# A change to a kernel

A Trainium2 kernel in Tile. Each change is traced through the code before it is run; then its result is given, and at the end why.

## The inputs

From the reference program:

~~~python
D_MODEL = 1024
BATCH = 1
SEQ = 512
DEPTH = 1
NSA_HEADS = 8
NSA_KV_GROUPS = 2
NSA_HEAD_DIM = 64
CMP_LEN = 32
CMP_STRIDE = 16
CMP_HIDDEN = 256
SEL_BLOCK = 64
SEL_TOPK = 16
WINDOW = 512
MLA_HEADS = 8
MLA_NOPE = 64
MLA_ROPE = 32
MLA_V = 64
MLA_Q_RANK = 384
MLA_KV_RANK = 256
ROPE_THETA = 10000.0
D_FF = 4 * D_MODEL
Q_BLOCK = 128
EPS = 1e-6
FORCE_BONUS = 1000.0
NSA_HG = NSA_HEADS // NSA_KV_GROUPS
NSA_Q_DIM = NSA_HEADS * NSA_HEAD_DIM
NSA_KV_DIM = NSA_KV_GROUPS * NSA_HEAD_DIM
IN_SPLITS = (NSA_Q_DIM, NSA_KV_DIM, NSA_KV_DIM, NSA_KV_DIM, NSA_KV_DIM, NSA_KV_DIM, NSA_KV_DIM,
             3 * NSA_HEADS, MLA_Q_RANK, MLA_KV_RANK, MLA_ROPE, D_MODEL, D_MODEL)
IN_DIM = sum(IN_SPLITS)
MIX_WIDTH = D_MODEL
M_HEADS = 4
M_HEAD_DIM = (MIX_WIDTH // 2) // M_HEADS
M_WIDTH = M_HEADS * M_HEAD_DIM
CONV_WIDTH = 4
CHUNK = 64
D_HEADS = 4
D_HEAD_DIM = (MIX_WIDTH // 2) // (2 * D_HEADS)
D_WIDTH = D_HEADS * 2 * D_HEAD_DIM
P_HEADS = 8
N_KEYS = 128
P_TOPK = 16
def setup_inputs(seed=0):
    out = dict(first_inputs(seed))
    for name, value in second_inputs(seed + 1).items():
        if name != "x":
            out[name + "_2"] = value
    return out
def setup_inputs(seed=0):
    import zlib
    import numpy as np
    out = dict(_drawn_inputs(seed))
    spreads = {}
    factors = {'b_ada': 3.286,
     'g_mix': 4.855,
     'pe_ck': 8.0,
     'w_ck1': 2.669,
     'pe_cv': 6.224,
     'g_cq': 8.0,
     'g_ckv': 8.0,
     'ada_b_2': 3.416,
     'norm1_g_2': 8.0,
     'conv_b_2': 25.184,
     'mlstm_norm_g_2': 8.0,
     'lambda_q1_2': 3.866,
     'lambda_k1_2': 3.61,
     'lambda_q2_2': 4.738,
     'lambda_k2_2': 4.072,
     'diff_norm_g_2': 8.0,
     'norm2_g_2': 8.0,
     'peer_w_query_2': 3.432,
     'peer_sub_keys_2': 3.425,
     'peer_u_2': 3.867,
     'peer_v_2': 3.453,
     'final_g_2': 8.416}
    for name, (base, spread) in spreads.items():
        noise = np.random.default_rng([zlib.crc32(name.encode()), seed]).standard_normal(out[name].shape)
        drawn = base * np.exp(spread * noise) if base else spread * noise
        out[name] = __import__('jax').numpy.asarray(drawn.astype(out[name].dtype))
    for name, factor in factors.items():
        out[name] = (out[name] * factor).astype(out[name].dtype)
    return out
~~~

## The kernel

This version passes the check below. Parts that the changes do not touch are left out, as marked.

~~~python
import math
from contextlib import ExitStack
import numpy as np
import concourse.bacc as bacc
import concourse.bass as bass
import concourse.tile as tile
from concourse import mybir
# ... lines 8 to 13 stand in the diff
OP = mybir.AluOpType
AX = mybir.AxisListType.X
PSUM = bass.MemoryType.PSUM
DRAM = bass.MemoryType.DRAM
S = 512
D = 1024
KD = D // 128
NT = S // 128
EPS = 1e-6
BIG = 1e30
def host_constants():
    f = np.float32
    c = {}
    p = np.arange(128)
    c["ident"] = np.eye(128, dtype=f)
    kk = np.arange(512) - 384
    dist = p[:, None] - kk[None, :]
    c["negd"] = np.where(dist >= 0, -dist, -BIG).astype(f)
    c["cmask"] = np.where(dist >= 0, 0.0, -BIG).astype(f)
    inv = (10000.0 ** (-np.arange(16) / 16.0)).astype(f)
    ang = np.arange(S, dtype=f)[:, None] * inv[None, :]
    cos, sin = np.cos(ang).T.astype(f), np.sin(ang).T.astype(f)
    cc = np.concatenate([cos, cos], 0)
    ss = np.concatenate([-sin, sin], 0)
    c["qtab"] = np.concatenate([np.ones((64, S), f), cc, ss], 0).astype(f)
    c["ktab"] = np.concatenate([cc, cc, ss, ss], 0).astype(f)
    sel = np.zeros((128, 128), f)
    sel[p, 64 + p % 64] = 1.0
    c["sel"] = sel
    c["bdk"] = np.concatenate([np.repeat((p[:, None] // 64 == np.arange(2)[None, :]), 32, 1),
                               np.zeros((128, 32))], 1).astype(f)
    c["bdv"] = np.repeat((p[:, None] // 32 == np.arange(4)[None, :]), 64, 1).astype(f)
    slopes = 2.0 ** -(np.arange(8) + 1.0)
    qs = np.zeros((128, 4))
# ... lines 48 to 50 left out
    c["qs"] = qs.astype(f)
    t = np.arange(S).reshape(NT, 128)
    ce = 16 * np.arange(32) + 31
    dc = t[:, :, None] - ce[None, None, :]
    nd = np.where((dc >= 0) & (np.arange(32) < 31), -dc, -BIG)
    c["cnd"] = np.broadcast_to(nd.transpose(1, 0, 2)[:, :, None, :], (128, NT, 8, 32)).reshape(128, -1).astype(f)
    sl = np.zeros((8, 32))
    for j in range(4):
        for g in range(2):
            sl[2 * j + g] = slopes[4 * g + j]
    sel4 = np.zeros((128, 4, 128), f)
    for i in range(4):
# ... lines 63 to 68 stand in the diff
def pack(c, names):
    off, parts, o = {}, [], 0
    for n in names:
        off[n] = (o, c[n].shape[1])
        parts.append(c[n])
        o += c[n].shape[1]
    return np.ascontiguousarray(np.concatenate(parts, 1)), off
# ... lines 76 to 82 stand in the diff
V2 = [("ada_b_2", 48), ("c_2", 8), ("norm1_g_2", 8), ("norm2_g_2", 8), ("conv_w_2", 32), ("conv_b_2", 8), ("mlstm_norm_g_2", 4),
      ("diff_norm_g_2", 1)]
class K:
    def __init__(self, tc, A, offs, tap):
        self.tc, self.nc, self.A, self.offs, self.tap = tc, tc.nc, A, offs, tap
        self.es = ExitStack()
        self.n = 0
    def pool(self, name, bufs=1, side=None, space=None, es=None):
        kw = {}
        if space is not None:
            kw["space"] = space
        if side is not None:
            kw["side"] = side
        if space is None or space == PSUM:
            kw["reuse_waits"] = "tile"
        return (es or self.es).enter_context(self.tc.tile_pool(name=name, bufs=bufs, **kw))
    def base(self):
# ... lines 100 to 102 left out
        self.w_es = ExitStack()
# ... lines 104 to 106 left out
        self.psum("ps1", mm=3, sc=2, tp=2, av=1)
        self.dram = self.pool("dram", 1, space=DRAM)
        self.ident = self.const.tile([128, 128], FT, name="ident")
# ... lines 110 to 118 left out
        self.ps = self.pool(name, 1, space=PSUM, es=self.psum_es)
        self.banks = banks
    def bank(self, tag="mm"):
        return self.ps.tile([128, 512], FT, name=tag, tag=tag, bufs=self.banks[tag])
    def taps(self, name, ap, shape=None):
        if name in self.tap:
            t = self.tap[name]
            self.nc.sync.dma_start(t, ap)
# ... lines 127 to 136 left out
        ps = self.bank("tp")
# ... lines 138 to 141 left out
    def split(self, view, shape=None, tag="w", pool=None, bufs=None, hi_eng="act", lo_eng="dve"):
        nc = self.nc
        pool = pool or self.wsp
        shape = shape or list(view.shape)
        kw = {} if bufs is None else {"bufs": bufs}
        hi = pool.tile(shape, FR, name=tag + "h", tag=tag + "h", **kw)
        lo = pool.tile(shape, FR, name=tag + "l", tag=tag + "l", **kw)
        self.split_to(hi, lo, view, hi_eng, lo_eng)
        return hi, lo
    def split_to(self, hi, lo, view, hi_eng="act", lo_eng="dve"):
        nc = self.nc
        if hi_eng == "act":
            nc.scalar.copy(hi, view)
        elif hi_eng == "dve":
            nc.vector.tensor_copy(hi, view)
        else:
            nc.gpsimd.tensor_copy(hi, view)
        eng = nc.vector if lo_eng == "dve" else nc.gpsimd
        eng.tensor_tensor(lo, view, hi, OP.subtract)
    def mm3(self, out, a, b, first, last):
        nc = self.nc
        nc.tensor.matmul(out, a[0], b[0], start=first, stop=False)
        nc.tensor.matmul(out, a[0], b[1], start=False, stop=False)
        nc.tensor.matmul(out, a[1], b[0], start=False, stop=last)
    def wload(self, w, c0, n, kc=KD, k0=0):
        t = self.wraw.tile([128, 8, 256], FT, name="wraw", tag="wraw")
        v = t.rearrange("p a b -> p (a b)")[:, :kc * n].rearrange("p (k n) -> p k n", k=kc)
# ... lines 169 to 181 stand in the diff
        kc = unit[0].shape[1]
        for k in range(kc):
            self.mm3(ps, (unit[0][:, k, :], unit[1][:, k, :]), (rhs[0][:, k, :], rhs[1][:, k, :]),
                     k == 0, k == kc - 1)
        return ps
    def ada(self, w, bias, ccol, part, mod, pool):
        nc = self.nc
        acc = pool.tile([128, 2048], FT, name="adacc", tag="adacc", bufs=1)
        for k in range(KD):
            t = self.wraw.tile([128, 8, 256], FT, name="wraw", tag="wraw").rearrange("p a b -> p (a b)")
# ... lines 192 to 194 left out
            else:
                nc.vector.scalar_tensor_tensor(acc, t, ccol[:, k:k + 1], acc, op0=OP.mult, op1=OP.add)
        ps = self.bank("tp")
# ... lines 198 to 200 left out
        nc.vector.tensor_tensor(mod[:, part * 16:(part + 1) * 16], ps[:, :16],
                                bias[:, part * 16:(part + 1) * 16], OP.add)
    def rinv(self, ps, n, pool, name):
        nc = self.nc
        r = pool.tile([128, 512], FT, name=name, tag="rinv")
        nc.scalar.activation(r, ps, AF.Sqrt, bias=self.eps, scale=1.0 / n)
# ... lines 207 to 213 left out
        nc.tensor.matmul(ps, self.ones, sq, start=first, stop=last)
# ... lines 215 to 225 left out
def softmax_head(kk, pool, lhsT, rhs, T, bias, scale, sums):
    nc = kk.nc
    n = (T + 1) * 128
    sc = kk.bank("sc")
# ... lines 230 to 256 left out
def block1(kk, stop=None):
    nc, A, tc = kk.nc, kk.A, kk.tc
    ph = ExitStack()
    v1 = kk.vecs(V1, "v1")
    kk.v2 = kk.vecs(V2, "v2")
# ... lines 262 to 270 left out
        xr = xp.tile([128, NT, D], FT, name="xr")
# ... lines 272 to 285 left out
    onT = tuple(ao.tile([128, 4, S], FR, name="on" + n) for n in "hl")
    C = consts(ao, "consts2")
# ... lines 288 to 293 left out
    with ExitStack() as es:
        cp = kk.pool("cmp", 1, es=es)
        raw = kk.wload(win, 512, 256)
# ... lines 297 to 351 left out
    kz, vr = {}, {}
    for nm, c0 in (("s", 768), ("w", 1024)):
        raw = kk.wload(win, c0, 256)
        u = kk.wunit(raw[:, :, 0:128])
        ps = kk.projT(u, h)
# ... lines 357 to 362 left out
        ps = kk.projT(u, h)
        vt = npool.tile([128, S], FT, name="vt", tag="sneg", bufs=3)
        nc.scalar.copy(vt, ps)
        ps = kk.bank("tp")
        for t in range(NT):
            nc.tensor.transpose(ps[:, t * 128:(t + 1) * 128], vt[:, t * 128:(t + 1) * 128], kk.ident)
        v = npool.tile([128, NT, 128], FT, name="vr" + nm)
        nc.vector.tensor_copy(v, ps.rearrange("p (t n) -> p t n", t=NT))
        vr[nm] = v
    qp = []
# ... lines 373 to 385 left out
    raw = kk.wload(win, 1280, 128)
    ps = kk.projT(kk.wunit(raw), h)
    gT = npool.tile([32, S], FT, name="gT")
    nc.scalar.activation(gT, ps[:32, :], AF.Sigmoid)
    ps = kk.bank("tp")
# ... lines 391 to 395 left out
    for T in range(NT):
        q0 = T * 128
        o = npool.tile([128, S], FT, name="o", tag="o", bufs=2)
        sc = kk.bank("sc")
# ... lines 400 to 460 left out
    with ExitStack() as es:
# ... lines 462 to 467 left out
        for i in range(5):
# ... lines 469 to 471 left out
            raw, o = units[i]
# ... lines 473 to 481 left out
        ps = kk.projT(kk.wunit(wkr), h)
        kt = cp.tile([128, S], FT, name="kt", tag="sq", bufs=2)
        nc.vector.tensor_tensor(kt, ps, C["ktab"], OP.mult)
        ps = kk.bank("mm")
        nc.tensor.matmul(ps, C["sel"], kt, start=True, stop=True)
        nc.scalar.copy(krot[64:128, :], ps[64:128, :])
        for a, (lo, hi, g, n) in enumerate(((0, 3, v1["g_cq"], 384), (3, 5, v1["g_ckv"], 256))):
# ... lines 489 to 492 left out
        raw = kk.wload(A["w_uv"], 0, 512, kc=2)
        u = kk.wsp.tile([128, 8, 128], FR, name="wh", tag="wh").rearrange("p a b -> p (a b)").rearrange(
            "p (k n) -> p k n", k=2)
        l = kk.wsp.tile([128, 8, 128], FR, name="wl", tag="wl").rearrange("p a b -> p (a b)").rearrange(
            "p (k n) -> p k n", k=2)
# ... lines 498 to 520 left out
        ps = kk.projT(kk.wunit(e), (cT[0][:, 0:3, :], cT[1][:, 0:3, :]))
        qm = ap_.tile([128, S], FT, name="qm", tag="qm", bufs=2)
        nc.vector.tensor_tensor(qm, ps, C["qtab"], OP.mult)
        u = kk.wsp.tile([128, 8, 128], FR, name="wh", tag="wh")[:, :2, :64]
        l = kk.wsp.tile([128, 8, 128], FR, name="wl", tag="wl")[:, :2, :64]
        kk.split_to(u, l, rk[:, :, (i % 4) * 64:(i % 4) * 64 + 64])
        ps = kk.bank("mm")
# ... lines 528 to 534 left out
        for T in range(NT):
# ... lines 536 to 548 left out
    for T in range(NT):
        out_T(kk, o[:, T, :], omT, T, ap_)
    gd = [kk.dram.tile([128, KD, S], FT, name=f"gd{i}") for i in range(2)]
# ... lines 552 to 583 left out
    kk.x_es = ExitStack()
    kk.xp = kk.pool("x1", 1, side="right", es=kk.x_es)
# ... lines 586 to 601 left out
    with ExitStack() as es:
        fp = kk.pool("mlp", 1, es=es)
        for q in range(4):
            r = tuple(fp.tile([128, KD, S], FR, name="r" + n, tag="r" + n, bufs=2) for n in "hl")
            for c in range(0, 1024, 256):
                raw = kk.wload(A["w_fc1"], q * 1024 + c, 256)
# ... lines 608 to 615 left out
            for c in range(0, D, 256):
                raw = kk.wload(A["w_fc2"], c, 256, k0=q * 8)
# ... lines 618 to 631 left out
def block2(kk):
    nc, A = kk.nc, kk.A
# ... lines 634 to 638 left out
    pb = kk.pool("b2", 1, es=ph)
    C = {}
    t = pb.tile(list(A["consts3"].shape), FT, name="consts3")
    nc.sync.dma_start(t, A["consts3"])
    C = {n: t[:, o:o + w] for n, (o, w) in kk.offs["consts3"].items()}
    with ExitStack() as es:
        np_ = kk.pool("n2", 1, es=es)
        sc = np_.tile([128, KD], FT, name="siluc")
# ... lines 647 to 662 left out
    ge = kk.pool("mgate", 1, es=ge_es)
# ... lines 664 to 671 left out
    wh = kk.wsp.tile([128, 8, 128], FR, name="wh", tag="wh")[:, :, :64]
    wl = kk.wsp.tile([128, 8, 128], FR, name="wl", tag="wl")[:, :, :64]
    kk.split_to(wh, wl, gw)
    ps = kk.bank("mm")
    for k in range(KD):
        kk.mm3(ps[:64, :], (wh[:, k, :], wl[:, k, :]), (h[0][:, k, :], h[1][:, k, :]), k == 0, k == KD - 1)
    g4 = lambda name: ge.tile([4, S], FT, name=name)
# ... lines 679 to 682 left out
    nc.scalar.activation(ax, ax, AF.Exp, scale=-1.0)
# ... lines 684 to 690 left out
    for T in range(NT):
        sl = slice(T * 128, T * 128 + 128)
        last = slice(T * 128 + 127, T * 128 + 128)
# ... lines 694 to 703 left out
    nc.scalar.activation(em, em, AF.Exp, scale=-1.0)
    ps = kk.bank("tp")
    pairs = [(j, T) for T in range(NT) for j in range(T + 1)]
    for i, (j, T) in enumerate(pairs):
        nc.tensor.transpose(ps[:, i * 4:i * 4 + 4], bt[:, T, j * 128:(j + 1) * 128], kk.ident[:4, :4])
    for T in range(NT):
# ... lines 710 to 715 left out
        ps = kk.projT(kk.wunit(c0), h)
# ... lines 717 to 727 left out
    for c in range(4):
        raw = kk.wload(win, c * 256, 256)
# ... lines 730 to 732 left out
    def rows(c0, dst):
        for c in range(2):
            raw = kk.wload(win, c0 + c * 256, 256)
# ... lines 736 to 745 left out
    for c in range(2):
        raw = kk.wload(win, 1536 + c * 256, 256)
# ... lines 748 to 753 left out
    for hd in range(4):
# ... lines 755 to 762 left out
        for j in range(NT):
            n = S - j * 128
            W = ma.tile([128, S], FT, name="W", tag="W", bufs=2)
            for T in range(j, NT):
                i = pairs.index((j, T))
                src = cd[:, T, :] if T == j else cc[:, T * 128:(T + 1) * 128]
                nc.scalar.activation(W[:, T * 128:(T + 1) * 128], src, AF.Exp, bias=gc[:, i * 4 + hd:i * 4 + hd + 1],
                                     scale=-1.0)
            sc = kk.bank("sc")
# ... lines 772 to 792 left out
    def head_norm(o, g, scale, mul, k0):
        ss = pb.tile([128, NT * 4], FT, name="hss", tag="hss", bufs=2)
        junk = pb.tile([128, 128], FT, name="junk", tag="junk", bufs=2)
        for T in range(NT):
            for i in range(4):
                nc.scalar.activation(junk, o[:, T, i, :], AF.Square, accum_out=ss[:, T * 4 + i:T * 4 + i + 1])
        nc.scalar.activation(ss, ss, AF.Sqrt, bias=kk.eps, scale=1.0 / 128)
# ... lines 800 to 815 left out
    with ExitStack() as es:
# ... lines 817 to 822 left out
        for i in range(2):
            nc.vector.scalar_tensor_tensor(lj, lv[:, 2 * i, :], 1.0, lv[:, 2 * i + 1, :], op0=OP.mult, op1=OP.mult,
                                           accum_out=lam[:, i:i + 1])
# ... lines 826 to 829 left out
        for w, c0 in (("q", 2056), ("k", 2568)):
            for c in range(2):
                raw = kk.wload(win, c0 + c * 256, 256)
# ... lines 833 to 848 left out
        for i in range(4):
            av = kk.bank("av")
            for T in range(NT):
# ... lines 852 to 858 left out
                nc.vector.scalar_tensor_tensor(Pm[0][:, :n], Pm[1][:, :n], sm[:, 1:2], Pm[0][:, :n],
                                               op0=OP.mult, op1=OP.add)
# ... lines 861 to 864 left out
            nc.scalar.copy(od[:, :, i, :], av.rearrange("p (t n) -> p t n", t=NT))
        kk.taps("od", od.rearrange("p a b c -> p (a b c)"))
        head_norm(od, v2["diff_norm_g_2"], 1.0 - (0.8 - 0.6), None, 4)
    with ExitStack() as es:
        np_ = kk.pool("n3", 1, es=es)
        ssq = kk.bank("sc")
        for c in range(0, D, 256):
            raw = kk.wload(A["w_out_2"], c, 256)
            for j in range(2):
                i = c // 128 + j
                ps = kk.projT(kk.wunit(raw[:, :, j * 128:(j + 1) * 128]), oT)
                nc.vector.scalar_tensor_tensor(x1[:, i, :], ps, mod[:, 16 + i:17 + i], x1[:, i, :],
                                               op0=OP.mult, op1=OP.add)
                kk.sumsq(ssq, x1[:, i, :], i, i == 0, i == KD - 1, np_)
        kk.taps("x4T", x1)
        kk.norm_mod(x1, v2["norm2_g_2"], mod[:, 24:32], mod[:, 32:40], ssq, h, np_)
    ph.close()
    for i in (0, 1):
# ... lines 883 to 889 stand in the diff
    mod = kk.mod2
    x1 = kk.x1
    kk.psum("ps3", mm=2, g=2, tr=2, act=2)
    u_view = A["peer_u_2"].rearrange("(i j) d -> j i d", j=128)
    v_view = A["peer_v_2"].rearrange("(i j) d -> j i d", j=128)
    gd = kk.dram.tile([128, NE, ND * 128], FT, name="gd_p")
    xrd = kk.dram.tile([128, NT, D], FT, name="xrd")
    gad = kk.dram.tile([128, NE, ND * 128], FT, name="gad")
    with ExitStack() as es:
        tp_ = kk.pool("xrow", 2, es=es)
        for t in range(NT):
            xs = tp_.tile([128, D], FT, name="xs", tag="xs")
            for q in range(2):
                ps = kk.bank("g")
                for k in range(4):
                    nc.tensor.transpose(ps[:, k * 128:(k + 1) * 128], x1[:, q * 4 + k, t * 128:(t + 1) * 128], kk.ident)
# ... lines 906 to 929 stand in the diff
        nc.scalar.dma_start(sk, A["peer_sub_keys_2"].rearrange("h p n k -> n (h p) k"))
        for c in range(8):
            raw = kk.wload(A["peer_w_query_2"], c * 256, 256)
            for j in range(2):
                i = 2 * c + j
# ... lines 935 to 1002 stand in the diff
        nc.scalar.activation(g, g, AF.Exp)
        sm = tk.tile([128, 8], FT, name="gsm", tag="gsm", bufs=1)
# ... lines 1005 to 1126 stand in the diff
    nc.scalar.dma_start(fg, A["final_g_2"][None, :].to_broadcast([128, D]))
    for q in range(2):
        ps = kk.bank("act")
        for k in range(4):
            nc.tensor.matmul(ps[:, k * 128:(k + 1) * 128], mod[:, 40 + q * 4 + k:41 + q * 4 + k].to_broadcast([128, 128]),
                             kk.ident, start=True, stop=True)
        nc.scalar.copy(g2[:, q * 512:(q + 1) * 512], ps)
    for t in range(NT):
        xr = fp.tile([128, D], FT, name="xr", tag="xr", bufs=2)
        nc.scalar.dma_start(xr, xrd[:, t, :])
        y = fp.tile([128, D], FT, name="fy", tag="fy", bufs=2)
        for q in range(2):
            sl = slice(q * 512, (q + 1) * 512)
            src = gacc[t][:, sl] if t < NG else accs[t - NG][q]
            nc.vector.tensor_tensor(y[:, sl], src, g2[:, sl], OP.mult)
        nc.vector.tensor_tensor(y, y, xr, OP.add)
        sq = fp.tile([128, D], FT, name="fsq", tag="fsq", bufs=1)
        ss = fp.tile([128, 1], FT, name="fss", tag="fss", bufs=2)
        nc.scalar.activation(sq, y, AF.Square, accum_out=ss)
        nc.scalar.activation(ss, ss, AF.Sqrt, bias=kk.eps, scale=1.0 / D)
        nc.vector.reciprocal(ss, ss)
# ... lines 1148 to 1154 stand in the diff
peer_sub_keys_2 peer_u_2 peer_v_2 final_g_2""".split()
FLAT = ("c", "c_2", "pe_ck", "pe_cv", "conv_w_2")
def kernel(**inputs):
    arrays, offs = {}, {}
    for n in INPUTS:
        a = np.asarray(inputs[n])
        if n in FLAT:
            a = a.reshape(-1)
        elif a.ndim > 1:
            a = a[0]
        arrays[n] = np.ascontiguousarray(a)
    hc = host_constants()
    for i, names in enumerate((C0, C1, C2, C3, C4)):
        arrays[f"consts{i}"], offs[f"consts{i}"] = pack(hc, names)
    nc = bacc.Bacc("TRN2", target_bir_lowering=False, num_devices=1)
    A = {n: nc.dram_tensor(f"in_{n}", a.shape, mybir.dt.from_np(a.dtype), kind="ExternalInput").ap()
         for n, a in arrays.items()}
    out = nc.dram_tensor("out", (S, D), FT, kind="ExternalOutput").ap()
    with tile.TileContext(nc) as tc:
        kk = K(tc, A, offs, {})
# ... lines 1175 to 1179 left out
    r = run_bass_kernel_spmd(nc, [{f"in_{n}": a for n, a in arrays.items()}], core_ids=[0])
    return np.asarray(r.results[0]["out"]).reshape(1, S, D)
~~~

## The check

Each version is built for the chip and then run in the instruction-level simulator with its race detector on. The run must end, and the outputs must be finite and agree with the reference within bounds. A version can fail by a data race, a semaphore race, a deadlock, NaN or inf, wrong values, a read of memory that it has not written, or a refusal by the build. The simulator fills memory that was never written with NaN and refuses most reads of bytes that still belong to an earlier tile. Tile gives a tile its slot at its first write; tiles of one tag take their slots in the order in which the code first writes them, while other ready work may be reordered; a deadlock over slots is found when the kernel is built.

## Change 1, to the kernel above

~~~diff
--- before.py
+++ after.py
@@ -8,6 +8,7 @@
 from concourse.bass_utils import run_bass_kernel_spmd
 FT = mybir.dt.float32
 FR = mybir.dt.float32r
+BF = mybir.dt.bfloat16
 I32 = mybir.dt.int32
 U32 = mybir.dt.uint32
 AF = mybir.ActivationFunctionType
@@ -63,6 +64,9 @@
         sel4[i, i] = 1.0
     c["sel4"] = sel4.reshape(128, 512)
     c["tdiag"] = np.where(p[:, None] <= p[None, :], 0.0, BIG).astype(f)
+    st = np.cumsum([0] + [16 // (i + 1) for i in range(15)])
+    c["st"] = np.broadcast_to(st.astype(f)[None, :], (128, 16))
+    c["dst"] = np.broadcast_to(np.diff(st, prepend=0).astype(f)[None, :], (128, 16))
     c["iota"] = np.broadcast_to(p.astype(f)[None, :], (128, 128))
     c["csl"] = np.broadcast_to(sl.reshape(1, 256), (128, 256)).astype(f)
     return c
@@ -76,7 +80,7 @@
 C0 = ["ident"]
 C1 = ["negd", "bdk", "bdv", "qs", "cnd", "csl"]
 C2 = ["cmask", "qtab", "ktab", "sel"]
-C4 = ["iota"]
+C4 = ["iota", "st", "dst"]
 C3 = ["cmask", "sel4", "tdiag"]
 V1 = [("b_ada", 48), ("c", 8), ("g_mix", 8), ("g_mlp", 8), ("g_final", 8), ("g_cq", 3), ("g_ckv", 2),
       ("pe_ck", 16), ("pe_cv", 16)]
@@ -169,13 +173,13 @@
         src = w[k0 * 128:(k0 + kc) * 128, c0:c0 + n].rearrange("(k p) n -> p k n", p=128)
         self.nc.sync.dma_start(v, src)
         return v
-    def wunit(self, view):
+    def wunit(self, view, lo_eng="dve"):
         kc = view.shape[1]
         hi = self.wsp.tile([128, 8, 128], FR, name="wh", tag="wh")[:, :kc, :]
         lo = self.wsp.tile([128, 8, 128], FR, name="wl", tag="wl")[:, :kc, :]
         def sh(t):
             return t if len(view.shape) == 3 else t.rearrange("p k (a b) -> p k a b", a=view.shape[2])
-        self.split_to(sh(hi), sh(lo), view)
+        self.split_to(sh(hi), sh(lo), view, lo_eng=lo_eng)
         return hi, lo
     def projT(self, unit, rhs, tag="mm"):
         ps = self.bank(tag)
@@ -883,7 +887,8 @@
         kk.taps("h2" + "hl"[i], h[i].bitcast(FT))
 NG = 1
 ND = NT - NG
-NPRE = 24
+BOUND = 16
+NPRE = 48
 NE = 128
 def peer(kk, out):
     nc, A, h = kk.nc, kk.A, kk.h
@@ -906,24 +911,23 @@
                 nc.vector.tensor_copy(xs[:, q * 512:(q + 1) * 512], ps)
             nc.scalar.dma_start(xrd[:, t, :], xs)
     kk.x_es.close()
-    pers = ExitStack()
-    pp = kk.pool("pers", 1, es=pers, side="right")
-    h2r = [pp.tile([128, D], FT, name=f"h2r{t}") for t in range(NG)]
+    pp = kk.pool("pers", 1, side="right")
     widx = [pp.tile([128, 128], I32, name=f"widx{t}") for t in range(NG)]
     wg = [pp.tile([128, 128], FT, name=f"wg{t}") for t in range(NG)]
-    for t in range(NG):
-        for q in range(2):
-            pa, pb = kk.bank("tr"), kk.bank("tr")
-            for a, p in ((0, pa), (1, pb)):
-                for k in range(4):
-                    nc.tensor.transpose(p[:, k * 128:(k + 1) * 128],
-                                        h[a].bitcast(FT)[:, q * 4 + k, t * 128:(t + 1) * 128], kk.ident)
-            sl = h2r[t][:, q * 512:(q + 1) * 512]
-            nc.scalar.copy(sl, pa)
-            nc.vector.tensor_tensor(sl, sl, pb, OP.add)
-    sp_es = ExitStack()
-    sp = kk.pool("scores", 1, es=sp_es, side="right")
-    s = sp.tile([128, NT, 16, 128], FT, name="s")
+    tk_es = ExitStack()
+    tk = kk.pool("topk", 1, es=tk_es, side="right")
+    c4 = tk.tile(list(A["consts4"].shape), FT, name="c4")
+    nc.sync.dma_start(c4, A["consts4"])
+    C = {n: c4[:, o:o + w] for n, (o, w) in kk.offs["consts4"].items()}
+    iota = C["iota"]
+    sv = [tk.tile([128, 16, 16], FT, name=f"sv{t}") for t in range(NT)]
+    si = [tk.tile([128, 16, 16], U32, name=f"si{t}") for t in range(NT)]
+    def top16(vals, idx, x, scratch):
+        nc.vector.max(vals[:, 0:8], x)
+        nc.vector.max_index(idx[:, 0:8], vals[:, 0:8], x)
+        nc.vector.match_replace(scratch, vals[:, 0:8], x, -3e38)
+        nc.vector.max(vals[:, 8:16], scratch)
+        nc.vector.max_index(idx[:, 8:16], vals[:, 8:16], scratch)
     with ExitStack() as es:
         qp = kk.pool("query", 1, es=es)
         sk = qp.tile([128, 16, 128], FT, name="sk")
@@ -935,68 +939,99 @@
                 ps = kk.bank("tr")
                 nc.tensor.transpose(ps[:, :128], sk[:, i, :], kk.ident)
                 skT = qp.tile([128, 128], FT, name="skT", tag="skT", bufs=2)
-                nc.vector.tensor_copy(skT, ps[:, :128])
-                ps = kk.projT(kk.wunit(raw[:, :, j * 128:(j + 1) * 128]), h)
+                nc.scalar.copy(skT, ps[:, :128])
+                ps = kk.projT(kk.wunit(raw[:, :, j * 128:(j + 1) * 128], lo_eng="pool"), h)
                 qT = qp.tile([128, S], FT, name="qT", tag="qT", bufs=2)
                 nc.scalar.copy(qT, ps)
                 ps = kk.bank("g")
                 for t in range(NT):
                     nc.tensor.matmul(ps[:, t * 128:(t + 1) * 128], qT[:, t * 128:(t + 1) * 128], skT,
                                      start=True, stop=True)
-                nc.vector.tensor_copy(s[:, :, i, :], ps.rearrange("p (t n) -> p t n", t=NT))
+                s = qp.tile([128, S], FT, name="s", tag="s", bufs=3)
+                nc.scalar.copy(s, ps)
+                for t in range(NT):
+                    sc = qp.tile([128, 128], FT, name="s2", tag="s2", bufs=2)
+                    top16(sv[t][:, i, :], si[t][:, i, :], s[:, t * 128:(t + 1) * 128], sc)
     kk.w_es.close()
     up = kk.pool("up", 1)
-    gel = {}
-    def u_tile(j, spill):
+    def u_load(j):
         raw = up.tile([128, D], FT, name="ur", tag="ur", bufs=3)
         nc.sync.dma_start(raw, u_view[j])
-        hi = up.tile([128, KD, 128], FR, name="uh", tag="uh", bufs=2)
-        lo = up.tile([128, KD, 128], FR, name="ul", tag="ul", bufs=2)
-        for q in range(2):
-            ps = kk.bank("tr")
-            for k in range(4):
-                nc.tensor.transpose(ps[:, k * 128:(k + 1) * 128], raw[:, (q * 4 + k) * 128:(q * 4 + k + 1) * 128],
-                                    kk.ident)
-            v = ps.rearrange("p (k n) -> p k n", k=4)
-            kk.split_to(hi[:, q * 4:q * 4 + 4, :], lo[:, q * 4:q * 4 + 4, :], v)
-        ps = kk.bank("act")[:, :ND * 128]
-        for k in range(KD):
-            kk.mm3(ps, (hi[:, k, :], lo[:, k, :]), (h[0][:, k, NG * 128:], h[1][:, k, NG * 128:]), k == 0, k == KD - 1)
-        ga = up.tile([128, ND * 128], FT, name="ga", tag="ga", bufs=3)
+        return raw
+    def u_pair():
+        return (up.tile([128, KD, 128], FR, name="uh", tag="uh", bufs=2),
+                up.tile([128, KD, 128], FR, name="ul", tag="ul", bufs=2))
+    def u_trans(raw, u, q):
+        ps = kk.bank("tr")
+        for k in range(4):
+            nc.tensor.transpose(ps[:, k * 128:(k + 1) * 128], raw[:, (q * 4 + k) * 128:(q * 4 + k + 1) * 128],
+                                kk.ident)
+        kk.split_to(u[0][:, q * 4:q * 4 + 4, :], u[1][:, q * 4:q * 4 + 4, :], ps.rearrange("p (k n) -> p k n", k=4))
+    def u_mm(ps, u, q):
+        for k in range(q * 4, q * 4 + 4):
+            kk.mm3(ps, (u[0][:, k, :], u[1][:, k, :]), (h[0][:, k, NG * 128:], h[1][:, k, NG * 128:]),
+                   k == 0, k == KD - 1)
+    def u_gelu(ps):
+        ga = up.tile([128, ND * 128], FT, name="ga", tag="ga", bufs=4)
         nc.scalar.activation(ga, ps, AF.Gelu)
-        if spill:
-            nc.scalar.dma_start(gad[:, j, :], ga)
         return ga
-    tk_es = ExitStack()
-    tk = kk.pool("topk", 1, es=tk_es)
-    iota = tk.tile([128, 128], FT, name="iota")
-    nc.sync.dma_start(iota, A["consts4"])
-    st_es = ExitStack()
-    stp = kk.pool("stage", 1, es=st_es)
-    def top16(vals, idx, x, scratch):
-        nc.vector.max(vals[:, 0:8], x)
-        nc.vector.max_index(idx[:, 0:8], vals[:, 0:8], x)
-        nc.vector.match_replace(scratch, vals[:, 0:8], x, -3e38)
-        nc.vector.max(vals[:, 8:16], scratch)
-        nc.vector.max_index(idx[:, 8:16], vals[:, 8:16], scratch)
+    pre = [i * NE // NPRE for i in range(NPRE)]
+    staged, last = [], [False]
+    def u_stream():
+        raw = {i: u_load(pre[i]) for i in range(2)}
+        us, act, his, los = {}, None, None, None
+        for i in range(-1, NPRE + 1):
+            for sub in range(4):
+                t = None
+                if sub % 2 == 1 and staged and (sub == 1 or last[0]):
+                    nc.sync.dma_start(*staged.pop(0))
+                if sub % 2 == 0 and i + 1 < NPRE:
+                    if sub == 0:
+                        us[i + 1] = u_pair()
+                        if i + 3 < NPRE + 1 and i + 2 >= 2:
+                            raw[i + 2] = u_load(pre[i + 2])
+                    q = sub // 2
+                    t = (kk.bank("tr"), us[i + 1][0][:, q * 4:q * 4 + 4, :], us[i + 1][1][:, q * 4:q * 4 + 4, :])
+                    for k in range(4):
+                        nc.tensor.transpose(t[0][:, k * 128:(k + 1) * 128],
+                                            raw[i + 1][:, (q * 4 + k) * 128:(q * 4 + k + 1) * 128], kk.ident)
+                if sub == 0 and act is not None:
+                    nc.scalar.dma_start(gad[:, pre[i - 1], :], u_gelu(act))
+                    act = None
+                if 0 <= i < NPRE:
+                    if sub == 0:
+                        act = kk.bank("act")[:, :ND * 128]
+                    for k in (2 * sub, 2 * sub + 1):
+                        kk.mm3(act, (us[i][0][:, k, :], us[i][1][:, k, :]),
+                               (h[0][:, k, NG * 128:], h[1][:, k, NG * 128:]), k == 0, k == KD - 1)
+                if los is not None:
+                    v = los[0].rearrange("p (k n) -> p k n", k=4)
+                    nc.vector.tensor_tensor(los[2], v, los[1], OP.subtract)
+                if his is not None:
+                    nc.scalar.copy(his[1], his[0].rearrange("p (k n) -> p k n", k=4))
+                los, his = his, t
+                yield
+    stp = kk.pool("stage", 1, es=tk_es, side="right")
     def route(T):
-        sv = tk.tile([128, 16, 16], FT, name="sv", tag="sv", bufs=1)
-        si = tk.tile([128, 16, 16], U32, name="si", tag="si", bufs=1)
-        for i in range(16):
-            sc = tk.tile([128, 128], FT, name="s2", tag="s2", bufs=2)
-            top16(sv[:, i, :], si[:, i, :], s[:, T, i, :], sc)
         sif = tk.tile([128, 16, 16], FT, name="sif", tag="sif", bufs=1)
-        nc.vector.tensor_copy(sif, si)
-        cand = tk.tile([128, 8, 16, 16], FT, name="cand", tag="cand", bufs=1)
-        sv2 = sv.rearrange("p (h a) k -> p a h k", a=2)
+        nc.vector.tensor_copy(sif, si[T])
+        cand = tk.tile([128, 8, 50], FT, name="cand", tag="cand", bufs=1)
+        sv2 = sv[T].rearrange("p (h a) k -> p a h k", a=2)
         si2 = sif.rearrange("p (h a) k -> p a h k", a=2)
-        nc.vector.tensor_tensor(cand, sv2[:, 0, :, :, None].to_broadcast([128, 8, 16, 16]),
-                                sv2[:, 1, :, None, :].to_broadcast([128, 8, 16, 16]), OP.add)
+        o = 0
+        for lo, hi, n in ((0, 1, 16), (1, 2, 8), (2, 3, 5), (3, 4, 4), (4, 5, 3), (5, 8, 2), (8, 16, 1)):
+            m = hi - lo
+            nc.vector.tensor_tensor(cand[:, :, o:o + m * n].rearrange("p h (a b) -> p h a b", a=m),
+                                    sv2[:, 0, :, lo:hi, None].to_broadcast([128, 8, m, n]),
+                                    sv2[:, 1, :, None, 0:n].to_broadcast([128, 8, m, n]), OP.add)
+            o += m * n
+            yield
         fv = tk.tile([128, 8, 16], FT, name="fv", tag="fv", bufs=1)
         fp = tk.tile([128, 8, 16], U32, name="fp", tag="fp", bufs=1)
         for i in range(8):
-            sc = tk.tile([128, 256], FT, name="c2", tag="c2", bufs=2)
-            top16(fv[:, i, :], fp[:, i, :], cand[:, i].rearrange("p a b -> p (a b)"), sc)
+            sc = tk.tile([128, 50], FT, name="c2", tag="c2", bufs=2)
+            top16(fv[:, i, :], fp[:, i, :], cand[:, i, :], sc)
+            yield
         res = tk.tile([128, 3, 128], FT, name="res", tag="res", bufs=1)
         g = res[:, 2, :].rearrange("p (h k) -> p h k", h=8)
         nc.vector.tensor_tensor(g, fv, fv[:, :, 0:1].to_broadcast([128, 8, 16]), OP.subtract)
@@ -1005,122 +1040,226 @@
         nc.vector.tensor_reduce(sm, g, AX, OP.add)
         nc.vector.reciprocal(sm, sm)
         nc.vector.tensor_tensor(g, g, sm[:, :, None].to_broadcast([128, 8, 16]), OP.mult)
-        for a in range(2):
-            pi = tk.tile([128, 8, 16], U32, name="pi", tag="pi", bufs=1)
-            if a == 0:
-                nc.vector.tensor_scalar(pi, fp, 4, None, op0=OP.logical_shift_right)
-            else:
-                nc.vector.tensor_scalar(pi, fp, 15, None, op0=OP.bitwise_and)
-            pf = tk.tile([128, 128], FT, name="pf", tag="pf", bufs=1)
-            nc.vector.tensor_copy(pf, pi.rearrange("p h k -> p (h k)"))
-            oh = tk.tile([128, 128, 16], FT, name="oh", tag="oh", bufs=1)
-            nc.vector.tensor_tensor(oh, iota[:, None, 0:16].to_broadcast([128, 128, 16]),
-                                    pf[:, :, None].to_broadcast([128, 128, 16]), OP.is_equal)
-            o4 = oh.rearrange("p (h k) c -> p h k c", h=8)
-            nc.vector.tensor_tensor(o4, o4, si2[:, a, :, None, :].to_broadcast([128, 8, 16, 16]), OP.mult)
-            nc.vector.tensor_reduce(res[:, a, :], oh, AX, OP.add)
-        return res
-    def scatter(T, res):
+        pf = tk.tile([128, 128], FT, name="pf", tag="pf", bufs=1)
+        nc.vector.tensor_copy(pf, fp.rearrange("p h k -> p (h k)"))
+        yield
+        ge = tk.tile([128, 128, 16], BF, name="ge", tag="ge", bufs=1)
+        tm = tk.tile([128, 128, 16], BF, name="tm", tag="tm", bufs=1)
+        pb = pf[:, :, None].to_broadcast([128, 128, 16])
+        nc.vector.tensor_tensor(ge, pb, C["st"][:, None, :].to_broadcast([128, 128, 16]), OP.is_ge)
+        yield
+        di = tk.tile([128, 8, 16], FT, name="di", tag="di", bufs=1)
+        nc.vector.tensor_copy(di[:, :, 0:1], si2[:, 0, :, 0:1])
+        yield
+        nc.vector.tensor_tensor(di[:, :, 1:], si2[:, 0, :, 1:], si2[:, 0, :, 0:15], OP.subtract)
+        yield
+        nc.gpsimd.tensor_tensor(tm, ge, C["dst"][:, None, :].to_broadcast([128, 128, 16]), OP.mult)
+        yield
+        yield from (None,) * 3
+        ss = tk.tile([128, 128], FT, name="ss", tag="ss", bufs=1)
+        nc.vector.tensor_reduce(ss, tm, AX, OP.add)
+        yield
+        nc.vector.tensor_tensor(pf, pf, ss, OP.subtract)
+        yield
+        g4 = ge.rearrange("p (h k) c -> p h k c", h=8)
+        nc.gpsimd.tensor_tensor(g4, g4, di[:, :, None, :].to_broadcast([128, 8, 16, 16]), OP.mult)
+        yield
+        yield from (None,) * 3
+        nc.vector.tensor_reduce(res[:, 0, :], ge, AX, OP.add)
+        yield
+        nc.vector.tensor_tensor(tm, iota[:, None, 0:16].to_broadcast([128, 128, 16]), pb, OP.is_equal)
+        yield
+        t4 = tm.rearrange("p (h k) c -> p h k c", h=8)
+        nc.gpsimd.tensor_tensor(t4, t4, si2[:, 1, :, None, :].to_broadcast([128, 8, 16, 16]), OP.mult)
+        yield
+        yield from (None,) * 3
+        nc.vector.tensor_reduce(res[:, 1, :], tm, AX, OP.add)
+        yield
+        routed[T] = res
+    def scatter(T):
+        res = routed[T]
         ps = kk.bank("g")
         for a in range(3):
             nc.tensor.transpose(ps[:, a * 128:(a + 1) * 128], res[:, a, :], kk.ident)
         rT = tk.tile([128, 3, 128], FT, name="rT", tag="rT", bufs=2)
         nc.scalar.copy(rT, ps[:, :384].rearrange("p (a n) -> p a n", a=3))
-        stg = stp.tile([128, 128, 128], FT, name="stg", tag="stg", bufs=1)
-        for t4 in range(32):
-            ps = kk.bank("g")
-            for q in range(4):
-                t = t4 * 4 + q
-                a = tk.tile([128, 128], FT, name="oa", tag="oa", bufs=3)
-                b = tk.tile([128, 128], FT, name="ob", tag="ob", bufs=3)
-                nc.vector.tensor_scalar(a, iota, rT[:, 0, t:t + 1], rT[:, 2, t:t + 1], op0=OP.is_equal, op1=OP.mult)
-                nc.gpsimd.tensor_scalar(b, iota, rT[:, 1, t:t + 1], None, op0=OP.is_equal)
-                nc.tensor.matmul(ps[:, q * 128:(q + 1) * 128], a, b, start=True, stop=True)
-            nc.scalar.copy(stg[:, :, t4 * 4:t4 * 4 + 4].rearrange("p j t -> p t j"),
-                           ps.rearrange("p (t j) -> p t j", t=4))
-        for q in range(4):
-            nc.scalar.dma_start(gd[:, q * 32:(q + 1) * 32, (T - NG) * 128:(T - NG + 1) * 128],
-                                stg[:, q * 32:(q + 1) * 32, :])
-    for T in range(NT):
-        res = route(T)
-        if T < NG:
+        stg = [stp.tile([128, 64, 128], FT, name="stg", tag="stg", bufs=3) for _ in range(2)]
+        ab, bank = {}, {}
+        for step in range(35):
+            g = step
+            if g < 32:
+                ab[g] = [tk.tile([128, 4, 128], FT, name="o" + "ij"[a], tag="o" + "ij"[a], bufs=3) for a in range(2)]
+                for a in range(2):
+                    nc.vector.tensor_tensor(ab[g][a], iota[:, None, :].to_broadcast([128, 4, 128]),
+                                            rT[:, a, g * 4:g * 4 + 4, None].to_broadcast([128, 4, 128]), OP.is_equal)
+            g = step - 1
+            if 0 <= g < 32:
+                for q in range(4):
+                    nc.scalar.activation(ab[g][0][:, q, :], ab[g][0][:, q, :], AF.Copy,
+                                         scale=rT[:, 2, g * 4 + q:g * 4 + q + 1])
+            g = step - 2
+            if 0 <= g < 32:
+                bank[g] = kk.bank("g")
+                for q in range(4):
+                    nc.tensor.matmul(bank[g][:, q * 128:(q + 1) * 128], ab[g][0][:, q, :], ab[g][1][:, q, :],
+                                     start=True, stop=True)
+            g = step - 3
+            if 0 <= g < 32:
+                pv = bank[g].rearrange("p (t j) -> p t j", t=4)
+                for q in range(2):
+                    nc.scalar.copy(stg[q][:, :, g * 4:g * 4 + 4].rearrange("p j t -> p t j"),
+                                   pv[:, :, q * 64:(q + 1) * 64])
+            yield
+        for q in range(8):
+            staged.append((gd[:, q * 16:(q + 1) * 16, (T - NG) * 128:(T - NG + 1) * 128],
+                           stg[q // 4][:, (q % 4) * 16:(q % 4) * 16 + 16, :]))
+    routed = {}
+    order = list(range(NG, NT)) + list(range(NG))
+    fill = u_stream()
+    def advance(gen, n=1):
+        for _ in range(n):
+            if next(gen, 0) == 0:
+                return False
+        return True
+    man = kk.tc.manual_schedule()
+    man.__enter__()
+    first = route(order[0])
+    while advance(first, 2):
+        advance(fill)
+    for a, T in enumerate(order):
+        nxt = route(order[a + 1]) if a + 1 < NT else iter(())
+        if T >= NG:
+            for n, _ in enumerate(scatter(T)):
+                advance(fill)
+                advance(nxt, 2)
+            last[0] = a == ND - 1
+            while advance(nxt, 3):
+                advance(fill)
+            advance(fill, BOUND)
+        else:
             e = tk.tile([128, 128], FT, name="ef", tag="ef", bufs=1)
-            nc.vector.scalar_tensor_tensor(e, res[:, 0, :], 128.0, res[:, 1, :], op0=OP.mult, op1=OP.add)
+            nc.vector.scalar_tensor_tensor(e, routed[T][:, 0, :], 128.0, routed[T][:, 1, :], op0=OP.mult, op1=OP.add)
             nc.vector.tensor_copy(widx[T], e)
-            nc.vector.tensor_copy(wg[T], res[:, 2, :])
+            nc.vector.tensor_copy(wg[T], routed[T][:, 2, :])
             kk.taps("widx", e)
-            kk.taps("wg", res[:, 2, :])
-        else:
-            scatter(T, res)
-    for j in range(NPRE):
-        u_tile(j, True)
-    st_es.close()
+            kk.taps("wg", routed[T][:, 2, :])
+    while advance(fill):
+        pass
+    for x in staged:
+        nc.sync.dma_start(*x)
     tk_es.close()
-    sp_es.close()
+    gp = kk.pool("gat", 1, side="right")
+    h2r = [gp.tile([128, D], FT, name=f"h2r{t}") for t in range(NG)]
+    gacc = [gp.tile([128, D], FT, name=f"gacc{t}") for t in range(NG)]
+    for t in range(NG):
+        for q in range(2):
+            pa, pb = kk.bank("tr"), kk.bank("tr")
+            for a, p in ((0, pa), (1, pb)):
+                for k in range(4):
+                    nc.tensor.transpose(p[:, k * 128:(k + 1) * 128],
+                                        h[a].bitcast(FT)[:, q * 4 + k, t * 128:(t + 1) * 128], kk.ident)
+            sl = h2r[t][:, q * 512:(q + 1) * 512]
+            nc.scalar.copy(sl, pa)
+            nc.vector.tensor_tensor(sl, sl, pb, OP.add)
     kk.psum("ps4", acc=2 * ND, tr=1, act=1)
     accs = [[kk.ps.tile([128, 512], FT, name=f"acc{t}{q}") for q in range(2)] for t in range(ND)]
     vp = kk.pool("vp", 1)
-    gr = []
-    if NG:
-        gp = kk.pool("gat", 1)
-    def v_tile(j, ga):
-        raw = vp.tile([128, D], FT, name="vr", tag="vr", bufs=3)
-        nc.sync.dma_start(raw, v_view[j])
-        vh = vp.tile([128, D], FR, name="vh", tag="vh", bufs=2)
-        vl = vp.tile([128, D], FR, name="vl", tag="vl", bufs=2)
-        kk.split_to(vh, vl, raw, lo_eng="pool")
-        gt = vp.tile([128, ND * 128], FT, name="gt", tag="gt", bufs=3)
-        nc.sync.dma_start(gt, gd[:, j, :])
-        nc.vector.tensor_tensor(gt, gt, ga, OP.mult)
-        wh = vp.tile([128, ND * 128], FR, name="wgh", tag="wgh", bufs=2)
-        wl = vp.tile([128, ND * 128], FR, name="wgl", tag="wgl", bufs=2)
-        kk.split_to(wh, wl, gt)
-        for t in range(ND):
+    gact = [gp.tile([128, 128], FT, name=f"gact{t}") for t in range(NG)]
+    junk = gp.tile([128, D], FT, name="gjunk")
+    AHEAD = 5
+    def g_load(t, tab, k):
+        r = gp.tile([128, D], FT, name="gr", tag="gr", bufs=AHEAD + 1)
+        nc.gpsimd.indirect_dma_start(out=r, out_offset=None, in_=A[tab],
+                                     in_offset=bass.IndirectOffsetOnAxis(ap=widx[t][:, k:k + 1], axis=0))
+        return r
+    def g_use(t, tab, k, r):
+        if tab == "peer_u_2":
+            nc.vector.scalar_tensor_tensor(junk, r, 1.0, h2r[t], op0=OP.mult, op1=OP.mult,
+                                           accum_out=gact[t][:, k:k + 1])
+            return
+        if k == 0:
+            nc.scalar.activation(gact[t], gact[t], AF.Gelu)
+            nc.vector.tensor_tensor(wg[t], wg[t], gact[t], OP.mult)
+            nc.vector.tensor_scalar(gacc[t], r, wg[t][:, 0:1], None, op0=OP.mult)
+        else:
+            nc.vector.scalar_tensor_tensor(gacc[t], r, wg[t][:, k:k + 1], gacc[t], op0=OP.mult, op1=OP.add)
+    gsteps = [(t, tab, k) for t in range(NG) for tab in ("peer_u_2", "peer_v_2") for k in range(128)]
+    grows = {}
+    def gather_upto(done, upto):
+        for i in range(done, upto):
+            for a in range(i, min(len(gsteps), i + AHEAD + 1)):
+                if a not in grows:
+                    grows[a] = g_load(*gsteps[a])
+            g_use(*gsteps[i], grows[i])
+        return max(done, upto)
+    uraw, us, gas, vraw, vs, gts, ws = {}, {}, {}, {}, {}, {}, {}
+    fresh = [j for j in range(NE) if j not in pre]
+    def load_u(it):
+        if it < NE and it not in pre:
+            uraw[it] = u_load(it)
+    def load_v(it):
+        if it < NE:
+            vraw[it] = vp.tile([128, D], FT, name="vr", tag="vr", bufs=4)
+            nc.sync.dma_start(vraw[it], v_view[it])
+            gts[it] = vp.tile([128, ND * 128], FT, name="gt", tag="gt", bufs=5)
+            nc.sync.dma_start(gts[it], gd[:, it, :])
+            if it in pre:
+                gas[it] = up.tile([128, ND * 128], FT, name="ga", tag="ga", bufs=4)
+                nc.sync.dma_start(gas[it], gad[:, it, :])
+    def v_split(it):
+        if it < NE:
+            vs[it] = (vp.tile([128, D], FR, name="vh", tag="vh", bufs=3), vp.tile([128, D], FR, name="vl", tag="vl", bufs=3))
+            kk.split_to(*vs[it], vraw[it], lo_eng="pool")
+    def weights(it):
+        g = gts[it]
+        nc.vector.tensor_tensor(g, g, gas[it], OP.mult)
+        ws[it] = (vp.tile([128, ND * 128], FR, name="wgh", tag="wgh", bufs=3),
+                  vp.tile([128, ND * 128], FR, name="wgl", tag="wgl", bufs=3))
+        kk.split_to(*ws[it], g, hi_eng="dve")
+    def v_mm(it, t):
+        if 0 <= it < NE:
             sl = slice(t * 128, (t + 1) * 128)
             for q in range(2):
-                kk.mm3(accs[t][q], (wh[:, sl], wl[:, sl]), (vh[:, q * 512:(q + 1) * 512], vl[:, q * 512:(q + 1) * 512]),
-                       j == 0, j == NE - 1)
-    def gathered(t):
-        act = gp.tile([128, 128], FT, name="gact", tag="gact", bufs=1)
-        junk = gp.tile([128, D], FT, name="gjunk", tag="gjunk", bufs=1)
-        steps = []
-        def one_u(k):
-            r = gp.tile([128, D], FT, name="gr", tag="gr", bufs=6)
-            nc.gpsimd.indirect_dma_start(out=r, out_offset=None, in_=A["peer_u_2"],
-                                         in_offset=bass.IndirectOffsetOnAxis(ap=widx[t][:, k:k + 1], axis=0))
-            nc.vector.scalar_tensor_tensor(junk, r, 1.0, h2r[t], op0=OP.mult, op1=OP.mult,
-                                           accum_out=act[:, k:k + 1])
-        def mid():
-            nc.scalar.activation(act, act, AF.Gelu)
-            nc.vector.tensor_tensor(wg[t], wg[t], act, OP.mult)
-        def one_v(k):
-            r = gp.tile([128, D], FT, name="gr", tag="gr", bufs=6)
-            nc.gpsimd.indirect_dma_start(out=r, out_offset=None, in_=A["peer_v_2"],
-                                         in_offset=bass.IndirectOffsetOnAxis(ap=widx[t][:, k:k + 1], axis=0))
-            if k == 0:
-                nc.vector.tensor_scalar(gacc[t], r, wg[t][:, 0:1], None, op0=OP.mult)
+                kk.mm3(accs[t][q], (ws[it][0][:, sl], ws[it][1][:, sl]),
+                       (vs[it][0][:, q * 512:(q + 1) * 512], vs[it][1][:, q * 512:(q + 1) * 512]),
+                       it == 0, it == NE - 1)
+    LAG = 2
+    done = 0
+    if True:
+        for it in range(3):
+            load_u(it)
+        load_v(0)
+        load_v(1)
+        nxt = [j for j in fresh]
+        def trans(it, q):
+            if it < NE and it not in pre:
+                if q == 0:
+                    us[it] = u_pair()
+                u_trans(uraw[it], us[it], q)
+        trans(0, 0)
+        trans(0, 1)
+        for it in range(NE + LAG):
+            load_u(it + 3)
+            load_v(it + 2)
+            v_mm(it - LAG, 0)
+            trans(it + 1, 0)
+            if 1 <= it <= NE:
+                weights(it - 1)
+            ps = None
+            if it < NE and it not in pre:
+                ps = kk.bank("act")[:, :ND * 128]
+                u_mm(ps, us[it], 0)
             else:
-                nc.vector.scalar_tensor_tensor(gacc[t], r, wg[t][:, k:k + 1], gacc[t], op0=OP.mult, op1=OP.add)
-        for k in range(128):
-            steps.append(lambda k=k: one_u(k))
-        steps.append(mid)
-        for k in range(128):
-            steps.append(lambda k=k: one_v(k))
-        return steps
-    gacc = [pp.tile([128, D], FT, name=f"gacc{t}") for t in range(NG)]
-    steps = [x for t in range(NG) for x in gathered(t)]
-    done = 0
-    for j in range(NE):
-        if j < NPRE:
-            ga = up.tile([128, ND * 128], FT, name="ga", tag="ga", bufs=3)
-            nc.sync.dma_start(ga, gad[:, j, :])
-        else:
-            ga = u_tile(j, False)
-        v_tile(j, ga)
-        upto = min(len(steps), (j + 1) * len(steps) // (NE - 6) + 1)
-        for x in steps[done:upto]:
-            x()
-        done = upto
+                v_mm(it - LAG, 1)
+            trans(it + 1, 1)
+            if ps is not None:
+                u_mm(ps, us[it], 1)
+                gas[it] = u_gelu(ps)
+            for t in range(1 if ps is not None else 2, ND):
+                v_mm(it - LAG, t)
+            v_split(it)
+            done = gather_upto(done, min(len(gsteps), (it + 1) * len(gsteps) // (NE - 6) + 1))
+    man.__exit__(None, None, None)
     fp = kk.pool("fin", 1)
     g2 = fp.tile([128, D], FT, name="g2")
     fg = fp.tile([128, D], FT, name="fg")
@@ -1148,7 +1287,6 @@
         nc.vector.scalar_tensor_tensor(y, y, ss, fg, op0=OP.mult, op1=OP.mult)
         nc.sync.dma_start(out[t * 128:(t + 1) * 128, :], y)
     kk.psum_es.close()
-    pers.close()
 INPUTS = """x c w_ada b_ada g_mix w_in pe_ck w_ck1 w_ck2 pe_cv w_cv1 w_cv2 g_cq w_uq g_ckv w_uk w_uv w_o_nsa w_o_mla
 w_out g_mlp w_fc1 w_fc2 g_final c_2 ada_w_2 ada_b_2 norm1_g_2 w_in_2 conv_w_2 conv_b_2 mlstm_gate_b_2
 mlstm_norm_g_2 lambda_q1_2 lambda_k1_2 lambda_q2_2 lambda_k2_2 diff_norm_g_2 w_out_2 norm2_g_2 peer_w_query_2
~~~

### Trace

1. Hunks in order.
 - `BF` dtype added.
 - Constants `st` and `dst`, each [128,16], join `iota` in `C4`, giving a [128,160] tile.
 - `wunit` gains `lo_eng`.
 - `NPRE` becomes 48; `BOUND = 16` is new.
 - `pers` holds only `widx` and `wg`. The `topk` pool moves right with four `sv`/`si`; the top-16 work moves into the query loop. The big `s` is gone.
 - `u_tile` becomes helpers plus the generator `u_stream` (tags `ur`, `uh`, `ul`, `ga`; banks `tr`, `act`).
 - `route` becomes a generator over 50 candidates, with bf16 tiles `ge` and `tm`.
 - `scatter` becomes a 35-step pipeline (`oi`, `oj`, `stg` bufs=3, bank `g`), its stores queued in `staged`.
 - `manual_schedule` is entered before the first `route` runs and left at the end of the expert loop.
 - `gat` holds `h2r`, `gacc`, `gact`, `junk`. The main loop is software-pipelined with `LAG = 2`. `pers.close()` goes.

2. Constants: 16//(i+1) gives 16,8,5,4,3,2,2,2,1 and six more 1s. `st` is 0,16,24,29,33,36,38,40,42,43,...,49: 16 entries. `dst` is 0,16,8,5,... The groups fill 16+8+5+4+3+3·2+8·1 = 50, matching `cand`. Does pruning lose a winner? With both lists sorted, pair (a,b) has (a+1)(b+1) pairs at least as large, so a winner needs a product of at most 16. Row widths 16,8,5,4,3,2,2,2,1... are exactly that bound.

3. Decode of position 30: `ge` is 1 for starts 0,16,24,29. The sum of `dst` is 29, and `pf - ss` = 1. The telescoped `di` sum gives si[3]. `pb` is a view of `pf`: its first use wants the raw position, and its later use, after the subtraction, wants the column. Both hold. `ge` is overwritten only after `tm` was formed from it. Differences lie within ±127, and bf16 holds integers that small exactly. The reductions write fp32 `ss` and `res`, so no low-precision accumulator appears. GpSimd operands `ge`, `tm`, `di` and the constants are all SBUF.

4. Are `sv[t]` and `si[t]` filled before `route`? The query loop covers all sixteen i and four t, and `s` comes from all 512 columns of bank `g`. The pool-side `lo` of `wunit` reads `raw`, in SBUF, so no PSUM operand reaches GpSimd.

5. Generator control: `next(gen, 0) == 0` is false for a yielded None. `route` yields 7+8+1 = 16, then 4 through the first pool multiply, 3 blanks, 3, 3 blanks, 3, 3 blanks, 1: 36. `advance(first, 2)` succeeds 18 times; the nineteenth call runs past the last yield and sets `routed`. During a scatter, 35 turns of two also exhaust it. `res` has one slot: the next `route` writes it only after scatter's first step has emitted the transposes and the `rT` copy.

6. Can `stg` with three slots stall? T=1 uses tiles 0,1; T=2 uses 2,3; T=3 uses 4,5. Tile 3 needs tile 0's four stores. After scatter 1, `advance(fill, BOUND)` gives 16 turns, containing four `sub == 1`, so four pops: exactly those of tile 0. The fill has (48+2)·4 = 200 turns; 18+51 = 69 are used by then. Tile 1's four stores pop during scatter 2's 35 turns. Tile 4 takes that slot, and tile 5 takes tile 2's, whose four stores pop in the second BOUND, turn 120. After scatter 3 the count is 171. Leftovers drain before `tk_es.close()`. No cycle.

7. `u_stream`, first trips: i=-1 sub 0 transposes half 0 of item 0; sub 1 writes hi; sub 2 writes lo. Half 1 follows at sub 2, sub 3, and i=0 sub 0. Matmuls at i=0 sub 0 use k=0,1 (half 0); k=4,5 come at sub 2, after half 1's lo. Bank `tr` (2) is reused four turns later; its last reader came at two. `uh` for i+1 is first written at (i, sub 1), after item i-1's matmuls ended at (i-1, sub 3). At `ur`, item 3 takes item 0's slot, already transposed. The Gelu at sub 0 precedes the new `act`, and its index `pre[i-1]` matches. Last trip i=48 emits only the Gelu of item 47.

8. Scatter pipeline: one-hots at g, scale at g+1, matmul at g+2, copy at g+3. `oi`/`oj` bufs=3: step 3 needs group 0, whose matmul was at step 2. Bank n is taken at step n+2, and bank n-2 was copied at n+1. Step 34 copies group 31. Stores cover q=0..7, j 0..127, and the [128,4,64] shapes agree. The `AF.Copy` with a per-partition scale is a [P,1] pointer scale: the Trainium skill's ScalarE activation tables page says scale may be a per-partition SBUF pointer, and that Copy has its own operand handling in the back end, which leaves a small doubt.

9. Space during routing, bytes per partition.
 - `topk`: 640+8192+1024+1600+1024+448+1536+32+512+8192+1024+3072+12288+512 = 40096.
 - `stage` 3·32768 = 98304; `pers` 1024.
 - `up` 12288+16384+6144 = 34816; h 32768.
 - Sum 207008. The SBUF page leaves about 208 KiB, so about 5,800 remain. The small persistents seen here (ident 512, ones about 512, `v1` and `v2` about 480 each, `mod` 192, eps) come to about 2.2 KiB; some allocations are left out. It appears to fit.
 - Final phase: 32768+34816+57856+37376+1024+about 28.1 KiB is near 193000.

10. Main loop in program order. `vr` holds it..it+2 of 4; `gt` it-1..it+2 of 5. `ws` and `vs` span at most three. For `ga` bufs=4, `pre` is 0,2,5,8,10,13,...: item 8, loaded at it=6, dies at it=9; meanwhile Gelus 6, 7 and load 10 allocate, three tiles. Item 5 sees Gelus 3, 4 and load 8, again three. Four slots suffice. `ur` item it+3 follows the transposes of it. `tr=1` and `act=1` are consumed before reuse. With `ps` None, t=0,1,2 run as 0, 1, then range(2,3); otherwise 0, then range(1,3). At it=129, item 127 closes the accumulation; start and stop each occur once per bank.

11. Gathers: 256 steps, six `gr` slots, loads i..i+5 after use of i-1. `upto` reaches 256 near it=121. `gact` is fully written by 128 accumulations before the Gelu at V's k=0. `widx` is written while `res` lives; `h2r` is computed before the loop.

12. Pool order: `stage` then `topk` close from one stack on the right; `gat` opens above `pers`. Removing `pers.close()` leaves closure to `kk.es`. `gad` and `gd` writes precede their reads in traced code, and Tile orders those accesses. `manual_schedule` is not described; program order has every slot release ahead of its reuse.

13. Weighing: no certain fault was found. The riskiest new access is tile 3 of `stg` taking tile 0's slot, closed by `advance(fill, BOUND)`, which issues exactly the four stores needed. Remaining doubts are the near-full SBUF, the Copy scale pointer and the undescribed manual schedule. The forecast is that it will pass.

Verdict before the run: it passes the check (chance of passing: 80 in 100).

### Result

The version passed the check.

## Why change 1 passed

A near version deadlocked:

~~~text
DeadlockException: Deadlock detected!
Tile xr_23594 (needed by I-23595, InstDMACopy from kernel.py::1276) is waiting for a slot of tag 'xr' (without tag= or offset=, a tile's tag is its name) of pool 'fin' (bufs=2); all of that tag's slots are held by xr_23568, xr_23581.
Tile vr_14330 (needed by I-14331, InstDMACopy from kernel.py::1203) is waiting for a slot of tag 'vr' (without tag= or offset=, a tile's tag is its name) of pool 'vp' (bufs=3); all of that tag's slots are held by vr_14263, vr_14269, vr_14273.
If the tiles on a line above must be live at the same time, raise bufs= for their tag or give some of them another tag.
  line 1312, in kernel: with tile.TileContext(nc) as tc:
~~~

From that version to this one:

~~~diff
--- before.py
+++ after.py
@@ -889,5 +889,5 @@
 ND = NT - NG
 BOUND = 16
-NPRE = 40
+NPRE = 48
 NE = 128
 def peer(kk, out):
@@ -973,5 +973,5 @@
                    k == 0, k == KD - 1)
     def u_gelu(ps):
-        ga = up.tile([128, ND * 128], FT, name="ga", tag="ga", bufs=3)
+        ga = up.tile([128, ND * 128], FT, name="ga", tag="ga", bufs=4)
         nc.scalar.activation(ga, ps, AF.Gelu)
         return ga
@@ -1200,14 +1200,14 @@
     def load_v(it):
         if it < NE:
-            vraw[it] = vp.tile([128, D], FT, name="vr", tag="vr", bufs=3)
+            vraw[it] = vp.tile([128, D], FT, name="vr", tag="vr", bufs=4)
             nc.sync.dma_start(vraw[it], v_view[it])
-            gts[it] = vp.tile([128, ND * 128], FT, name="gt", tag="gt", bufs=4)
+            gts[it] = vp.tile([128, ND * 128], FT, name="gt", tag="gt", bufs=5)
             nc.sync.dma_start(gts[it], gd[:, it, :])
             if it in pre:
-                gas[it] = up.tile([128, ND * 128], FT, name="ga", tag="ga", bufs=3)
+                gas[it] = up.tile([128, ND * 128], FT, name="ga", tag="ga", bufs=4)
                 nc.sync.dma_start(gas[it], gad[:, it, :])
     def v_split(it):
         if it < NE:
-            vs[it] = (vp.tile([128, D], FR, name="vh", tag="vh", bufs=2), vp.tile([128, D], FR, name="vl", tag="vl", bufs=2))
+            vs[it] = (vp.tile([128, D], FR, name="vh", tag="vh", bufs=3), vp.tile([128, D], FR, name="vl", tag="vl", bufs=3))
             kk.split_to(*vs[it], vraw[it], lo_eng="pool")
     def weights(it):
@@ -1258,6 +1258,5 @@
             for t in range(1 if ps is not None else 2, ND):
                 v_mm(it - LAG, t)
-            if 1 <= it:
-                v_split(it - 1)
+            v_split(it)
             done = gather_upto(done, min(len(gsteps), (it + 1) * len(gsteps) // (NE - 6) + 1))
     man.__exit__(None, None, None)
~~~

The main loop loads `vraw` two items ahead: iteration `it` calls `load_v(it + 2)` near its top. In the passing version the split that frees an older item is written earlier in program order than the load that takes its slot. In the passing version `v_split(it)` stands near the end of iteration `it`, after its matmuls, so item it-1 is already split when iteration `it` makes its load, and only items it, it+1 and it+2 are live, three tiles in the four slots of `vr`.

The near version had `bufs=3` and split one item late, with `v_split(it - 1)` at the end of iteration `it`. Items 0, 1 and 2 filled the slots by it=0. At it=1 `load_v(3)` needed a slot, but item 0 was released only by `v_split(0)`, further down that same iteration. That matches the message: a `vr` tile waits on pool `vp` (bufs=3), whose slots are held by vr_14263, vr_14269 and vr_14273. The `xr` line in pool `fin` is likely downstream: the final phase sits after the stalled loop.

The rule comes from the code and message together: inside `manual_schedule` a slot freed only by code written after the tile that reuses it deadlocks when that freeing code is itself held, directly or through other waits, behind the waiting instruction on its engine. By count, either the fourth slot or the moved split alone would close this; neither was run alone. The other edits (`NPRE`, and the `bufs` of `ga`, `gt`, `vh` and `vl`) are not needed for this fault by the same count. The near version was stopped at build, so no program existed.

The trace in hindsight. The forecast was right. Step 10 decided it: "`vr` holds it..it+2 of 4" is exactly the count that the near version broke, though the step did not say that the placement of `v_split(it)` keeps it. Step 13 ranked `stg` as the riskiest access instead; its store count recounts correctly. Step 12 rested on a guess about `manual_schedule`, and step 9 on persistent tiles in left-out lines. The result settles that the space fits, that the build and simulator take the `AF.Copy` scale pointer, and that slot order holds; the chip was not run.

To carry over. When a loop in a manual schedule loads tiles ahead, count for each tag the tiles live at the load line, including any whose last reader is written later in the same iteration, and compare that count with `bufs`.
